# Decoder block: two attentions, gated projections, routed 32-expert layer, final norm

A Trainium2 kernel in Tile, and a series of changes to it. Each change is traced through the code, then its result is given.

The kernel normalises 256 rows, projects them with weights split into a high and a low part, runs two attentions of 8 heads, gates and merges their outputs, and adds the result to `x1`. A router then picks two of 32 experts per row; experts take their rows through one-hot matmuls in slots of 32, and a dense path handles experts with more rows. TensorE does the matmuls and transposes into PSUM, ScalarE and VectorE evacuate and split, GpSimd takes some elementwise work, and weights arrive by DMA. Large SBUF regions (`Q0`, `Q1`, `S2`, `X` and others) are tags with one slot each, reused by successive tiles, while `sg` has 4 slots and `T2` has 5. Semaphores derived from reads and writes of each tile order the engines, and a slot passes on only after every accessor of its earlier tile has finished.

## The inputs

The reference program's inputs, by name, type and shape:

~~~text
x: float32 [1, 256, 2048]
norm1_g: float32 [1, 2048]
w_in: float32 [1, 2048, 10240]
b_gates: float32 [1, 4096]
w_out_moba: float32 [1, 1024, 2048]
w_out_dil: float32 [1, 1024, 2048]
w_o: float32 [1, 2048, 2048]
norm2_g: float32 [1, 2048]
w_group: float32 [1, 2048, 4]
b_group: float32 [1, 4]
w_expert: float32 [1, 2048, 32]
b_expert: float32 [1, 32]
w_gate: float32 [1, 32, 2048, 512]
w_up: float32 [1, 32, 2048, 512]
w_down: float32 [1, 32, 512, 2048]
norm_f_g: float32 [2048]
~~~

## The kernel

This version passes the check below.

~~~python
import math
from contextlib import ExitStack
import concourse.bass as bass
import concourse.tile as tile
from concourse import mybir
from concourse.masks import make_identity
from concourse._compat import with_exitstack
F32 = mybir.dt.float32
F32R = mybir.dt.float32r
BF16 = mybir.dt.bfloat16
I32 = mybir.dt.int32
AF = mybir.ActivationFunctionType
OP = mybir.AluOpType
AX = mybir.AxisListType
P = 128
D = 2048
KT = D // P
S = 256
NT = S // P
NH = 8
HD = 128
NE = 32
NG = 4
EPG = NE // NG
CAP = 32
QUAD = P // CAP
NQ = NE // QUAD
FE = 512
EPS = 1e-6
BIG = 1e30
CH = 512
BLOCKS = ((0, 512), (512, 512), (1024, 512), (1536, 256), (1792, 256))
@with_exitstack
def decoder_block(ctx, tc, x, g1T, w_in, b_gates, w_out_m, w_out_d, w_o, g2T, g2r, wr, br,
                  w_gate, w_up, w_down, gf, out):
    nc = tc.nc
    n = 2 * NH
    slopes = [2.0 ** (-8.0 * i / n) for i in range(1, n + 1)]
    slopes_m, slopes_d = slopes[0::2], slopes[1::2]
    scale = HD ** -0.5
    reg = ctx.enter_context(tc.tile_pool(name="reg", bufs=1))
    psum = ctx.enter_context(tc.tile_pool(name="psum", bufs=1, space=bass.MemoryType.PSUM))
    def region(tag, shape, dt=F32, name=None):
        return reg.tile(shape, dt, tag=tag, name=name or tag, bufs=1)
    def t2(shape, dt=F32, name="t2"):
        return reg.tile(shape, dt, tag="T2", name=name, bufs=5)
    def sm(shape, dt=F32, name="sm", bufs=6):
        return reg.tile(shape, dt, tag="sm", name=name, bufs=bufs)
    def acc(shape, name="acc"):
        return psum.tile(shape, F32, tag="acc", name=name, bufs=4)
    def tp(shape, name="tp"):
        return psum.tile(shape, F32, tag="tp", name=name, bufs=2)
    def at(shape, name="at"):
        return psum.tile(shape, F32, tag="at", name=name, bufs=2)
    HD2 = D // 2
    xs = region("X", [P, NT, D], name="xs")
    for t in range(NT):
        for i in range(2):
            nc.sync.dma_start(xs[:, t, i * HD2:(i + 1) * HD2], x[t * P:(t + 1) * P, i * HD2:(i + 1) * HD2])
    g1s = region("g1s", [P, KT])
    nc.scalar.dma_start(g1s, g1T)
    scal = region("scal", [P, 4])
    warm, one, r2 = scal[:, 0:1], scal[:, 1:2], scal[:, 2:4]
    nc.vector.memset(one, 1.0)
    nc.scalar.activation(out=warm, in_=one, func=AF.Sqrt)
    ident = region("ident", [P, P])
    make_identity(nc, ident)
    piece_no = [0]
    split_no = [0]
    S1 = region("S", [P, 4, 2, CH], F32R, name="S1")
    def load_piece(view, small=False):
        i = piece_no[0]
        piece_no[0] += 1
        nk = 1 if small else 8
        if small and i % 3 == 2:
            t = reg.tile([P, 1, CH], F32, tag="sg", name="raw1", bufs=4)
        elif small:
            j = i // 3 * 2 + i % 3
            t = S2s[:, j % 4:j % 4 + 1]
        else:
            t = region(f"W{i % 2}", [P, 8, CH], name="raw")
        step = 2 if i == 0 else nk
        for k0 in range(0, nk, step):
            nc.sync.dma_start(t[:, k0:k0 + step], view[:, k0:k0 + step])
        return t
    def split(raw):
        i = split_no[0] % 4
        split_no[0] += 1
        hi, lo = S1[:, i, 0], S1[:, i, 1]
        nc.scalar.activation(out=hi, in_=raw, func=AF.Copy)
        nc.vector.tensor_tensor(out=lo, in0=raw, in1=hi.bitcast(F32), op=OP.subtract)
        return hi, lo
    def split_weights(view, nk, small=False):
        step = 1 if small else 8
        for k0 in range(0, nk, step):
            raw = load_piece(view[:, k0:k0 + step], small)
            for kk in range(step):
                hi, lo = split(raw[:, kk])
                yield k0 + kk, hi, lo
    def project(view, nk, lhs, name, small=False, seen=None):
        a = [acc([P, CH], name=f"{name}{t}") for t in range(NT)]
        for k, hi, lo in split_weights(view, nk, small):
            lhs_hi, lhs_lo = lhs(k)
            if seen:
                seen(hi[:, 0:1].bitcast(F32))
            for t in range(NT):
                ts_ = slice(t * P, (t + 1) * P)
                nc.tensor.matmul(a[t], lhs_hi[:, ts_], hi, start=(k == 0), stop=False)
                nc.tensor.matmul(a[t], lhs_hi[:, ts_], lo, start=False, stop=False)
                nc.tensor.matmul(a[t], lhs_lo[:, ts_], hi, start=False, stop=(k == nk - 1))
        return a
    junk = region("Q0", [P, D], name="junk")
    junk1 = region("Q1", [P, D], name="junk1")
    diag = []
    for t in range(NT):
        ss = sm([P, 3], name="ss")
        for i, cs in enumerate((slice(0, HD2), slice(HD2, HD2 + CH), slice(HD2 + CH, D))):
            if t == 0 or i == 2:
                nc.scalar.activation(out=junk[:, cs], in_=xs[:, t, cs], func=AF.Square, accum_out=ss[:, i:i + 1])
            else:
                nc.vector.scalar_tensor_tensor(out=junk1[:, cs], in0=xs[:, t, cs], scalar=1.0, in1=xs[:, t, cs],
                                               op0=OP.mult, op1=OP.mult, accum_out=ss[:, i:i + 1])
        ms = sm([P, 1], name="ms")
        nc.vector.tensor_reduce(out=ms, in_=ss, axis=AX.X, op=OP.add)
        nc.vector.tensor_scalar(ms, ms, 1.0 / D, EPS, op0=OP.mult, op1=OP.add)
        sd = sm([P, 1], name="sd")
        nc.scalar.activation(out=sd, in_=ms, func=AF.Sqrt)
        rs = sm([P, 1], name="rs")
        nc.vector.reciprocal(rs, sd)
        dg = reg.tile([P, P], F32, tag="diag", name="diag", bufs=2)
        nc.vector.tensor_scalar(dg, ident, rs, None, op0=OP.mult)
        diag.append(dg)
    hTa, hTb = region("HAa", [P, 4, 2, S], F32R, name="hTa"), region("HAb", [P, 4, 2, S], F32R, name="hTb")
    hTc = region("HB", [P, 8, 2, S], F32R, name="hTc")
    def h_both(k):
        return hTc[:, k - 8] if k >= 8 else (hTa, hTb)[k // 4][:, k % 4]
    def norm_T(k0):
        p = tp([P, 2, S])
        for j in range(2):
            k = k0 + j
            for t in range(NT):
                nc.tensor.matmul(p[:, j, t * P:(t + 1) * P], xs[:, t, k * P:(k + 1) * P], diag[t],
                                 start=True, stop=True)
        for j in range(2):
            k = k0 + j
            h = h_both(k)
            nc.scalar.activation(out=h[:, 0], in_=p[:, j], func=AF.Copy, scale=g1s[:, k:k + 1])
            nc.vector.scalar_tensor_tensor(out=h[:, 1], in0=p[:, j], scalar=g1s[:, k:k + 1],
                                           in1=h[:, 0].bitcast(F32), op0=OP.mult, op1=OP.subtract)
    def h_parts(k):
        return h_both(k)[:, 0], h_both(k)[:, 1]
    qk_m = region("Q0", [P, 2, NH, S], name="qk_m")
    mid = region("Q1", [P, 4096], name="vm_qd")
    v_m = mid[:, 0:2048].rearrange("p (t c) -> p t c", t=NT)
    qT_d = mid[:, 2048:4096].rearrange("p (h s) -> p h s", h=NH)
    kT_d = region("Q2a", [P, NH, S], name="kT_d")
    v_d = region("Q2b", [P, NT, NH * HD], name="v_d")
    oT = [region(tag, [P, NH, 2, S], F32R, name="oT" + tag) for tag in ("OA", "OB")]
    w_in_v = w_in.rearrange("(k p) c -> p k c", p=P)
    slot_no = [0]
    W3 = 3 * P
    def col_chunk(c):
        return w_in_v[:, :, c * CH:(c + 1) * CH]
    def project_T(view, nk, parts, name, ahead=None, side=0, seen=None):
        tags = (("acc", 4),) * 4 if side == 0 else (("tp", 2), ("tp", 2), ("at", 2), ("at", 2))
        a = [psum.tile([P, 2, S], F32, tag=tag, name=f"{name}{i}", bufs=n) for i, (tag, n) in enumerate(tags)]
        if ahead:
            ahead(0)
        held = []
        for k, hi, lo in split_weights(view, nk):
            if ahead and k % 2 == 0 and k + 2 < nk:
                ahead(k + 2)
            held.append((k, hi, lo))
            if seen and k == 2:
                seen(hi[:, 0:1].bitcast(F32))
            if len(held) < (2 if k >= nk - 2 else 1):
                continue
            for i in range(4):
                bs = slice(i * P, (i + 1) * P)
                for kk, hi, lo in held:
                    h2 = parts(kk)
                    nc.tensor.matmul(a[i], hi[:, bs], h2, start=(kk == 0), stop=False)
                    nc.tensor.matmul(a[i][:, 0], lo[:, bs], h2[:, 0], start=False, stop=(kk == nk - 1))
            held = []
        return a
    def heads_T(c, dst, h0, mul, ahead=None):
        a = project_T(col_chunk(c), KT, h_both, "qk", ahead)
        for h in range(4):
            o = dst[:, h0 + h]
            nc.scalar.activation(out=o, in_=a[h][:, 0], func=AF.Copy, scale=mul)
            nc.vector.scalar_tensor_tensor(out=o, in0=a[h][:, 1], scalar=mul, in1=o, op0=OP.mult, op1=OP.add)
    def values(c, dst, c0):
        a = project(col_chunk(c), KT, h_parts, "v")
        for t in range(NT):
            nc.scalar.copy(out=dst[:, t, c0:c0 + CH], in_=a[t])
    def attend(h, qT, kT, v, slope, counted, o):
        i = slot_no[0] % 4
        slot_no[0] += 1
        s, pT = slots[i], slots[4 + i]
        ps = at([P, W3], name="ps")
        nc.tensor.matmul(ps[:, 0:P], qT[:, h, 0:P], kT[:, h, 0:P], start=True, stop=True)
        nc.tensor.matmul(ps[:, P:W3], qT[:, h, P:S], kT[:, h, :], start=True, stop=True)
        nc.vector.scalar_tensor_tensor(out=s, in0=dist, scalar=-slope, in1=ps, op0=OP.mult, op1=OP.add)
        nm = sm([P, 2], name="nm")
        ls = sm([P, 2], name="ls")
        rl = sm([P, 2], name="rl")
        parts = (slice(0, P), slice(P, W3))
        for q, sl in enumerate(parts):
            nc.vector.tensor_reduce(out=nm[:, q:q + 1], in_=s[:, sl], axis=AX.X, op=OP.max, negate=True)
        for q, sl in enumerate(parts):
            if counted:
                nc.scalar.activation(out=s[:, sl], in_=s[:, sl], func=AF.Exp, bias=nm[:, q:q + 1])
                nc.vector.scalar_tensor_tensor(out=s[:, sl], in0=s[:, sl], scalar=1.0, in1=cnt[:, sl],
                                               op0=OP.mult, op1=OP.mult, accum_out=ls[:, q:q + 1])
            else:
                nc.scalar.activation(out=s[:, sl], in_=s[:, sl], func=AF.Exp, bias=nm[:, q:q + 1],
                                     accum_out=ls[:, q:q + 1])
        nc.vector.reciprocal(rl, ls)
        for q, sl in enumerate(parts):
            nc.vector.tensor_scalar(s[:, sl], s[:, sl], rl[:, q:q + 1], None, op0=OP.mult)
        pt = at([P, 3, P], name="pt")
        for j in range(3):
            nc.tensor.transpose(pt[:, j], s[:, j * P:(j + 1) * P], ident)
        nc.scalar.copy(out=pT, in_=pt.rearrange("p a b -> p (a b)"))
        po = at([P, S], name="po")
        vh = slice(h * P, (h + 1) * P)
        nc.tensor.matmul(po, v[:, 0, vh], pT[:, 0:S], start=True, stop=False)
        nc.tensor.matmul(po[:, P:S], v[:, 1, vh], pT[:, S:W3], start=False, stop=True)
        nc.scalar.activation(out=o[:, 0], in_=po, func=AF.Copy)
        nc.vector.tensor_tensor(out=o[:, 1], in0=po, in1=o[:, 0].bitcast(F32), op=OP.subtract)
    qT_m, kT_m = qk_m[:, 0], qk_m[:, 1]
    heads_T(0, qT_m, 0, scale, norm_T)
    heads_T(2, kT_m, 0, 1.0)
    atmp = region("X", [P, 4096], name="atmp")
    dist = atmp[:, 0:W3]
    cnt = atmp[:, W3:2 * W3]
    slots = [atmp[:, (2 + i) * W3:(3 + i) * W3] for i in range(8)]
    di = slots[0].bitcast(I32)
    nc.gpsimd.iota(di[:, 0:P], pattern=[[-1, P]], base=0, channel_multiplier=1)
    nc.gpsimd.iota(di[:, P:W3], pattern=[[-1, 2 * P]], base=P, channel_multiplier=1)
    nc.gpsimd.tensor_copy(out=slots[3], in_=di)
    ge = slots[1]
    nc.vector.tensor_scalar(ge, slots[3], 0.0, None, op0=OP.is_ge)
    neg = slots[2]
    nc.vector.tensor_scalar(neg, slots[3], 0.0, BIG, op0=OP.is_lt, op1=OP.mult)
    nc.vector.tensor_tensor(out=dist, in0=slots[3], in1=neg, op=OP.add)
    nc.vector.tensor_scalar(cnt, slots[3], 128.0, None, op0=OP.is_le)
    for m in (4, 16):
        ai, af = slots[4].bitcast(I32), slots[5]
        nc.vector.tensor_scalar(ai, di, m - 1, None, op0=OP.bitwise_and)
        nc.vector.tensor_copy(out=af, in_=ai)
        nc.vector.tensor_scalar(af, af, 0.0, None, op0=OP.is_equal)
        nc.vector.tensor_tensor(out=cnt, in0=cnt, in1=af, op=OP.add)
    nc.vector.tensor_tensor(out=cnt, in0=cnt, in1=ge, op=OP.mult)
    for half in range(2):
        h0 = 4 * half
        if half:
            heads_T(half, qT_m, h0, scale)
            heads_T(2 + half, kT_m, h0, 1.0)
        values(4 + half, v_m, half * CH)
        for h in range(h0, h0 + 4):
            attend(h, qT_m, kT_m, v_m, slopes_m[h], False, oT[0][:, h])
    for half in range(2):
        h0 = 4 * half
        heads_T(6 + half, qT_d, h0, scale)
        heads_T(8 + half, kT_d, h0, 1.0)
        values(10 + half, v_d, half * CH)
        for h in range(h0, h0 + 4):
            attend(h, qT_d, kT_d, v_d, slopes_d[h], True, oT[1][:, h])
    ring = ["Q2", "HA", "HB", "OA", "OB", "W1", "W0", "S", "Q1"]
    halved = {"Q2": ("Q2a", "Q2b"), "HA": ("HAa", "HAb")}
    ring_no = [0]
    pieces = []
    for e in range(NE):
        gv = w_gate[e].rearrange("(p k) f -> p k f", k=KT)
        uv = w_up[e].rearrange("(p k) f -> p k f", k=KT)
        dv = w_down[e].rearrange("(a p j) c -> p a j c", a=2, j=2)
        for half in range(2):
            pieces += [v[:, 8 * half:8 * half + 8] for v in (gv, uv)]
        if e < NE - 1:
            pieces += [dv[:, a] for a in range(2)]
        else:
            pieces.append(None)
            pieces += [dv[:, :, :, b0:b0 + w] for b0, w in BLOCKS]
    loaded = []
    def ring_fetch(after=()):
        view = pieces[ring_no[0]]
        tag = ring[ring_no[0] % len(ring)]
        ring_no[0] += 1
        if view is None:
            if tag in halved:
                loaded.append([region(g, [P, D], name="room") for g in halved[tag]])
            else:
                t = region(tag, [P, 2, D], name="room")
                loaded.append([t[:, 0], t[:, 1]])
            return
        shape = list(view.shape)
        if len(shape) == 4:
            t = region(tag, shape, name="ew")
            for a in range(2):
                nc.sync.dma_start(t[:, a], view[:, a])
            loaded.append(t)
            return
        h = shape[1] // 2
        if tag in halved:
            parts = [region(g, [P, h, shape[2]], name="ewh") for g in halved[tag]]
        else:
            t = region(tag, shape, name="ew")
            parts = [t[:, 0:h], t[:, h:]]
        if not after and tag not in halved:
            nc.sync.dma_start(t, view)
        else:
            for i in range(2):
                if after:
                    nc.gpsimd.tensor_copy(out=parts[i][:, 0, 0:1], in_=after[i])
                nc.sync.dma_start(parts[i], view[:, i * h:(i + 1) * h])
        loaded.append([parts[j // h][:, j % h] for j in range(shape[1])])
    def ring_next():
        if not loaded:
            ring_fetch()
        return loaded.pop(0)
    marks = []
    def mark(v):
        marks.append(v)
        if len(marks) == 2:
            ring_fetch(marks)
            marks.clear()
    gT_hi = region("Q0", [P, KT, S], F32R, name="gT_hi")
    gT_lo = region("Q1", [P, KT, S], F32R, name="gT_lo")
    wm_v = w_out_m.rearrange("(k p) c -> p k c", p=P)
    wd_v = w_out_d.rearrange("(k p) c -> p k c", p=P)
    bgs = region("bgs", [P, 2 * KT])
    nc.scalar.dma_start(bgs, b_gates)
    late = []
    ring_fetch()
    def flush():
        for k, m in late:
            nc.scalar.activation(out=gT_hi[:, k], in_=m, func=AF.Copy)
            nc.vector.tensor_tensor(out=gT_lo[:, k], in0=m, in1=gT_hi[:, k].bitcast(F32), op=OP.subtract)
        late.clear()
    for c in range(4):
        cs = slice(c * CH, (c + 1) * CH)
        gates = []
        for g in range(2):
            a = project_T(col_chunk(12 + 4 * g + c), KT, h_both, "g", side=g)
            flush()
            sg = [reg.tile([P, 2, S], F32, tag="sg", name="sg", bufs=4) for _ in range(2)]
            for i in range(4):
                o = sg[i // 2][:, i % 2]
                col = g * KT + 4 * c + i
                nc.scalar.copy(out=o, in_=a[i][:, 0])
                nc.vector.tensor_tensor(out=o, in0=a[i][:, 1], in1=o, op=OP.add)
                nc.scalar.activation(out=o, in_=o, func=AF.Sigmoid, bias=bgs[:, col:col + 1])
                gates.append(o)
        for g in range(2):
            a = project_T((wm_v, wd_v)[g][:, :, cs], NH, lambda k, g=g: oT[g][:, k], "y", side=g,
                          seen=mark if c == 3 else None)
            for i in range(4):
                y = t2([P, S], name="yT")
                nc.scalar.copy(out=y, in_=a[i][:, 0])
                nc.vector.tensor_tensor(out=y, in0=a[i][:, 1], in1=y, op=OP.add)
                o = gates[4 * g + i]
                nc.gpsimd.tensor_tensor(out=o, in0=y, in1=o, op=OP.mult)
                if g == 1:
                    m = gates[i]
                    k = 4 * c + i
                    nc.gpsimd.tensor_tensor(out=m, in0=m, in1=o, op=OP.add)
                    late.append((k, m))
    x1 = region("X", [P, NT, D], name="x1")
    for t in range(NT):
        nc.sync.dma_start(x1[:, t], x[t * P:(t + 1) * P, :])
    S2s = region("S2", [P, 4, CH], name="S2s")
    piece_no[0] = 3
    wo_v = w_o.rearrange("(k p) c -> p k c", p=P)
    wrs = [reg.tile([P, 8, NG + NE], F32, tag="sg", name="wrs", bufs=4) for _ in range(2)]
    for i in range(2):
        nc.scalar.dma_start(wrs[i], wr[:, 8 * i:8 * i + 8])
    g2s = region("g2s", [P, KT])
    nc.scalar.dma_start(g2s, g2T)
    g2p = region("g2p", [P, KT])
    nc.scalar.dma_start(g2p, g2r)
    brs = region("brs", [P, NG + NE])
    nc.scalar.dma_start(brs, br.to_broadcast([P, NG + NE]))
    for i in range(2):
        nc.vector.tensor_tensor(out=wrs[i], in0=wrs[i],
                                in1=g2s[:, 8 * i:8 * i + 8].unsqueeze(2).to_broadcast([P, 8, NG + NE]), op=OP.mult)
    nc.scalar.activation(out=warm, in_=gates[-1][:, 0:1], func=AF.Sqrt, scale=0.0, bias=one)
    lg = [at([P, NG + NE], name=f"lg{t}") for t in range(NT)]
    ssq = sm([P, NT, 4], name="ssq")
    flush()
    step_no = [0]
    def spread(v):
        step_no[0] += 1
        if step_no[0] % 6 == 1 and step_no[0] < 60:
            mark(v)
    for c in range(4):
        cs = slice(c * CH, (c + 1) * CH)
        a = project(wo_v[:, :, cs], KT, lambda k: (gT_hi[:, k], gT_lo[:, k]), "o", small=True, seen=spread)
        for t in range(NT):
            nc.vector.tensor_tensor(out=x1[:, t, cs], in0=a[t], in1=x1[:, t, cs], op=OP.add)
        for t in range(NT):
            sq = t2([P, CH], name="sq")
            nc.scalar.activation(out=sq, in_=x1[:, t, cs], func=AF.Square, accum_out=ssq[:, t, c:c + 1])
        for t in range(NT):
            p = tp([P, 4, P])
            for j in range(4):
                nc.tensor.transpose(p[:, j], x1[:, t, c * CH + j * P:c * CH + (j + 1) * P], ident)
            xT = t2([P, 4, P], name="xT")
            if c == 3 and t == 1:
                nc.scalar.copy(out=xT, in_=p)
            else:
                nc.vector.tensor_copy(out=xT, in_=p)
            for j in range(4):
                k = 4 * c + j
                nc.tensor.matmul(lg[t], xT[:, j], wrs[k // 8][:, k % 8], start=(k == 0), stop=(k == KT - 1))
    mss = sm([P, NT], name="mss")
    nc.vector.tensor_reduce(out=mss, in_=ssq, axis=AX.X, op=OP.add)
    nc.vector.tensor_scalar(mss, mss, 1.0 / D, EPS, op0=OP.mult, op1=OP.add)
    nc.scalar.activation(out=mss, in_=mss, func=AF.Sqrt)
    nc.vector.reciprocal(r2, mss)
    rt = t2([P, CH], name="rt")
    rt_at = [0]
    def rtile(*shape):
        size = math.prod(shape)
        v = rt[:, rt_at[0]:rt_at[0] + size]
        rt_at[0] += size
        assert rt_at[0] <= CH
        if len(shape) == 2:
            v = v.rearrange("p (a b) -> p a b", a=shape[0])
        elif len(shape) == 3:
            v = v.rearrange("p (a b c) -> p a b c", a=shape[0], b=shape[1])
        return v
    L = rtile(NT, NG + NE)
    for t in range(NT):
        nc.vector.scalar_tensor_tensor(out=L[:, t], in0=lg[t], scalar=r2[:, t:t + 1], in1=brs,
                                       op0=OP.mult, op1=OP.add)
    desc = region("desc", [P, NE])
    nc.gpsimd.iota(desc, pattern=[[-1, NE]], base=NE, channel_multiplier=0,
                   allow_small_or_imprecise_dtypes=True)
    asc = region("asc", [P, CAP])
    nc.gpsimd.iota(asc, pattern=[[1, CAP]], base=1, channel_multiplier=0,
                   allow_small_or_imprecise_dtypes=True)
    tri = region("tri", [P, P], BF16)
    nc.gpsimd.memset(tri, 1.0)
    nc.gpsimd.affine_select(out=tri, in_=tri, compare_op=OP.is_gt, fill=0.0, base=0,
                            pattern=[[1, P]], channel_multiplier=-1)
    ones = region("ones", [P, P], BF16)
    nc.gpsimd.memset(ones, 1.0)
    def argmax(vals, width, onehot, m):
        nc.vector.tensor_reduce(out=m, in_=vals, axis=AX.X, op=OP.max)
        nc.vector.tensor_tensor(out=onehot, in0=vals, in1=m.unsqueeze(2).to_broadcast([P, NT, width]),
                                op=OP.is_equal)
        nc.vector.tensor_tensor(out=onehot, in0=onehot,
                                in1=desc[:, 0:width].unsqueeze(1).to_broadcast([P, NT, width]), op=OP.mult)
        f = rtile(NT)
        nc.vector.tensor_reduce(out=f, in_=onehot, axis=AX.X, op=OP.max)
        nc.vector.tensor_tensor(out=onehot, in0=onehot, in1=f.unsqueeze(2).to_broadcast([P, NT, width]),
                                op=OP.is_equal)
    lgr = L[:, :, 0:NG]
    ler = L[:, :, NG:NG + NE]
    gsel = rtile(NT, NG)
    gm = rtile(NT)
    argmax(lgr, NG, gsel, gm)
    ge_ = rtile(NT, NG)
    nc.vector.tensor_tensor(out=ge_, in0=lgr, in1=gm.unsqueeze(2).to_broadcast([P, NT, NG]), op=OP.subtract)
    nc.scalar.activation(out=ge_, in_=ge_, func=AF.Exp)
    x1p = region("Q0", [P, NT, KT, P], name="x1p")
    for t in range(NT):
        for i in range(2):
            nc.scalar.copy(out=x1p[:, t, :, 64 * i:64 * i + 64].rearrange("q k p -> q p k"),
                           in_=x1[:, t, HD2 * i:HD2 * (i + 1)].rearrange("q (p k) -> q p k", k=KT))
    gp = rtile(NT)
    nc.vector.tensor_reduce(out=gp, in_=ge_, axis=AX.X, op=OP.add)
    nc.vector.tensor_scalar(gsel, gsel, 1.0, BIG, op0=OP.subtract, op1=OP.mult)
    le = rtile(NT, NE)
    nc.vector.tensor_tensor(out=le.rearrange("p t (g e) -> p (t g) e", g=NG),
                            in0=ler.rearrange("p t (g e) -> p t g e", g=NG),
                            in1=gsel.unsqueeze(3).to_broadcast([P, NT, NG, EPG]), op=OP.add)
    oh1, oh2 = rtile(NT, NE), rtile(NT, NE)
    m1, m2 = rtile(NT), rtile(NT)
    argmax(le, NE, oh1, m1)
    nc.vector.scalar_tensor_tensor(out=le, in0=oh1, scalar=-2.0 * BIG, in1=le, op0=OP.mult, op1=OP.add)
    argmax(le, NE, oh2, m2)
    e2 = rtile(NT)
    nc.vector.tensor_tensor(out=e2, in0=m2, in1=m1, op=OP.subtract)
    nc.scalar.activation(out=e2, in_=e2, func=AF.Exp)
    den = rtile(NT)
    nc.vector.scalar_tensor_tensor(out=den, in0=e2, scalar=1.0, in1=gp, op0=OP.add, op1=OP.mult)
    w1 = rtile(NT)
    nc.vector.reciprocal(w1, den)
    w2 = rtile(NT)
    nc.vector.tensor_tensor(out=w2, in0=w1, in1=e2, op=OP.mult)
    held = region("held", [P, 2, NT, NE], name="held")
    r1, wt = held[:, 0], held[:, 1]
    rw = t2([P, CH], name="rw")
    M = rw[:, 0:32].bitcast(BF16).rearrange("p (t e) -> p t e", t=NT)
    nc.vector.tensor_tensor(out=M, in0=oh1, in1=oh2, op=OP.add)
    rank = [tp([P, NE], name=f"rank{t}") for t in range(NT)]
    nc.tensor.matmul(rank[0], tri, M[:, 0], start=True, stop=True)
    nc.tensor.matmul(rank[1], ones, M[:, 0], start=True, stop=False)
    nc.tensor.matmul(rank[1], tri, M[:, 1], start=False, stop=True)
    for t in range(NT):
        nc.vector.scalar_tensor_tensor(out=r1[:, t], in0=rank[t], scalar=1.0, in1=M[:, t],
                                       op0=OP.add, op1=OP.mult)
    tmp = rw[:, 192:256].rearrange("p (t e) -> p t e", t=NT)
    for t in range(NT):
        nc.vector.tensor_tensor(out=wt[:, t], in0=oh1[:, t], in1=w1[:, t:t + 1].to_broadcast([P, NE]), op=OP.mult)
        nc.vector.tensor_tensor(out=tmp[:, t], in0=oh2[:, t], in1=w2[:, t:t + 1].to_broadcast([P, NE]), op=OP.mult)
    nc.vector.tensor_tensor(out=wt, in0=wt, in1=tmp, op=OP.add)
    wov = region("wov", [P, NE, NT])
    nc.vector.scalar_tensor_tensor(out=wov.rearrange("p e t -> p t e"), in0=r1, scalar=float(CAP), in1=wt,
                                   op0=OP.is_gt, op1=OP.mult)
    pcnt = tp([P, NE], name="pcnt")
    nc.tensor.matmul(pcnt, ones, M[:, 0], start=True, stop=False)
    nc.tensor.matmul(pcnt, ones, M[:, 1], start=False, stop=True)
    counts = region("counts", [P, NE + 1], I32)
    cmax = sm([P, 1], name="cmax")
    nc.vector.tensor_reduce(out=cmax, in_=pcnt, axis=AX.X, op=OP.max)
    nc.vector.tensor_copy(out=counts[:, 0:NE], in_=pcnt)
    nc.vector.tensor_copy(out=counts[:, NE:NE + 1], in_=cmax)
    xq = region("S2", [P, 2, 8, P], name="xq")
    def onehots(q):
        es = slice(q * QUAD, (q + 1) * QUAD)
        og, ows = [], []
        for t in range(NT):
            o = t2([P, 3, QUAD, CAP], name="oh")
            nc.vector.tensor_tensor(out=o[:, 0], in0=r1[:, t, es].unsqueeze(2).to_broadcast([P, QUAD, CAP]),
                                    in1=asc.unsqueeze(1).to_broadcast([P, QUAD, CAP]), op=OP.is_equal)
            nc.vector.tensor_scalar(o[:, 1], o[:, 0], r2[:, t:t + 1], None, op0=OP.mult)
            nc.vector.tensor_tensor(out=o[:, 2], in0=o[:, 0],
                                    in1=wt[:, t, es].unsqueeze(2).to_broadcast([P, QUAD, CAP]), op=OP.mult)
            og.append(o[:, 1].rearrange("p e s -> p (e s)"))
            ows.append(o[:, 2])
        return og, ows
    def slots_T(ows):
        owT = reg.tile([P, S], F32, tag="owT", name="owT", bufs=2)
        p = tp([P, S])
        for t in range(NT):
            nc.tensor.transpose(p[:, t * P:(t + 1) * P], ows[t].rearrange("p e s -> p (e s)"), ident)
        nc.vector.tensor_copy(out=owT, in_=p)
        return owT
    def gather(og, k0):
        p = tp([P, 4, P])
        for j in range(4):
            for t in range(NT):
                nc.tensor.matmul(p[:, j], x1p[:, t, k0 + j], og[t], start=(t == 0), stop=(t == NT - 1))
        for j in range(4):
            k = k0 + j
            nc.scalar.activation(out=xq[:, k // 8, k % 8], in_=p[:, j], func=AF.Copy, scale=g2p[:, k:k + 1])
    def hidden(e, og=None):
        s0 = (e % QUAD) * CAP
        gu = at([P, S], name="gu")
        if og:
            gather(og, 0)
        for half in range(2):
            gw = ring_next()
            uw = ring_next()
            for j in range(8):
                k = 8 * half + j
                if og and j % 4 == 0 and k + 4 < KT:
                    gather(og, k + 4)
                lhsT = xq[:, half, j, s0:s0 + CAP]
                for c, rhs in enumerate((gw[j][:, 0:S], gw[j][:, S:FE], uw[j][:, 0:S], uw[j][:, S:FE])):
                    nc.tensor.matmul(gu[c * CAP:(c + 1) * CAP], lhsT, rhs, start=(k == 0), stop=(k == KT - 1))
        sil = t2([P, S], name="sil")
        nc.scalar.activation(out=sil[64:128], in_=gu[0:64], func=AF.Silu)
        hh = t2([P, S], name="hh")
        nc.vector.tensor_tensor(out=hh[64:128], in0=gu[64:128], in1=sil[64:128], op=OP.mult)
        ph = tp([P, 2, 64])
        hv = hh[64:128].rearrange("q (p j) -> q j p", j=2)
        for j in range(2):
            nc.tensor.transpose(ph[:, j], hv[:, j], ident[64:128, 64:128])
        hTe = t2([P, 2, 2, CAP], name="hTe")
        nc.vector.tensor_copy(out=hTe, in_=ph.rearrange("p j (a s) -> p j a s", a=2))
        return hTe
    def expert(e, y, og):
        s0 = (e % QUAD) * CAP
        hTe = hidden(e, og)
        py = acc([P, CH], name="py")
        for a in range(2):
            dw = ring_next()
            for j in range(2):
                for c in range(4):
                    nc.tensor.matmul(py[c * CAP:(c + 1) * CAP], hTe[:, j, a], dw[j][:, c * CH:(c + 1) * CH],
                                     start=(a == 0 and j == 0), stop=(a == 1 and j == 1))
        for c in range(4):
            src, dst = py[c * CAP:(c + 1) * CAP], y[c][s0:s0 + CAP]
            if c % 2:
                nc.vector.tensor_copy(out=dst, in_=src)
            else:
                nc.scalar.copy(out=dst, in_=src)
    def combine(owT, yc, b0, w):
        cs = slice(b0, b0 + w)
        for t in range(NT):
            p = acc([P, CH], name="pc")[:, 0:w]
            nc.tensor.matmul(p, owT[:, t * P:(t + 1) * P], yc, start=True, stop=True)
            nc.vector.tensor_tensor(out=x1[:, t, cs], in0=p, in1=x1[:, t, cs], op=OP.add)
    for q in range(NQ):
        og, ows = onehots(q)
        owT = None
        y = [reg.tile([P, CH], F32, tag="sg", name="y", bufs=4) for _ in range(4)]
        if q == NQ - 1:
            for c in range(4):
                nc.gpsimd.memset(y[c][P - CAP:P], 0.0)
        for e in range(q * QUAD, (q + 1) * QUAD):
            if e < NE - 1:
                expert(e, y, og if e % QUAD == 0 else None)
            if e % QUAD == 0:
                owT = slots_T(ows)
                if q == NQ - 1:
                    last = []
                    for t in range(NT):
                        o = t2([P, QUAD, CAP], name="ol")
                        nc.vector.tensor_copy(out=o, in_=ows[t][:, QUAD - 1:QUAD].to_broadcast([P, QUAD, CAP]))
                        last.append(o)
                    owl = slots_T(last)
            if e == min(NE - 2, (q + 1) * QUAD - 1):
                for c in range(4):
                    combine(owT, y[c], c * CH, CH)
    hTe = hidden(NE - 1)
    gfs, gfr = ring_next()
    nc.sync.dma_start(gfr[0:1], gf)
    nc.gpsimd.partition_broadcast(gfs, gfr[0:1])
    sf = region("bgs", [P, NT, len(BLOCKS)], name="sf")
    nc.scalar.activation(out=warm, in_=hTe[:, 0, 0, 0:1], func=AF.Sqrt, scale=0.0, bias=one)
    def last_down(b):
        w = BLOCKS[b][1]
        dw = ring_next()
        py = acc([P, CH], name="py")[:, 0:w]
        for i in range(4):
            nc.tensor.matmul(py[i * CAP:(i + 1) * CAP], hTe[:, i % 2, i // 2], dw[:, i // 2, i % 2],
                             start=True, stop=True)
        yl = t2([P, CH], name="yl")[:, 0:w]
        nc.scalar.copy(out=yl, in_=py)
        return yl
    def square_sums(b):
        b0, w = BLOCKS[b]
        cs = slice(b0, b0 + w)
        for t in range(NT):
            sq = t2([P, CH], name="sq")[:, 0:w]
            nc.scalar.activation(out=sq, in_=x1[:, t, cs], func=AF.Square, accum_out=sf[:, t, b:b + 1])
    def scale_g(b, eng):
        b0, w = BLOCKS[b]
        cs = slice(b0, b0 + w)
        for t in range(NT):
            eng.tensor_tensor(out=xg[:, t, cs], in0=x1[:, t, cs], in1=gfs[:, cs], op=OP.mult)
    def norm_out():
        rfs = []
        for t in range(NT):
            mf = sm([P, 1], name="mf")
            nc.vector.tensor_reduce(out=mf, in_=sf[:, t], axis=AX.X, op=OP.add)
            nc.vector.tensor_scalar(mf, mf, 1.0 / D, EPS, op0=OP.mult, op1=OP.add)
            nc.scalar.activation(out=mf, in_=mf, func=AF.Sqrt)
            rf = sm([P, 1], name="rf")
            nc.vector.reciprocal(rf, mf)
            rfs.append(rf)
        for t in range(NT):
            rf = rfs[t]
            for c in range(4):
                cs = slice(c * CH, (c + 1) * CH)
                if c == 3:
                    nc.vector.scalar_tensor_tensor(out=xg[:, t, cs], in0=x1[:, t, cs], scalar=rf, in1=gfs[:, cs],
                                                   op0=OP.mult, op1=OP.mult)
                elif t == 0:
                    nc.vector.tensor_scalar(xg[:, t, cs], xg[:, t, cs], rf, None, op0=OP.mult)
                else:
                    nc.scalar.activation(out=xg[:, t, cs], in_=xg[:, t, cs], func=AF.Copy, scale=rf)
                nc.sync.dma_start(out[t * P:(t + 1) * P, cs], xg[:, t, cs])
    xg = region(ring[len(pieces) % len(ring)], [P, NT, D], name="xg")
    yl = last_down(0)
    for b in range(len(BLOCKS)):
        nxt = last_down(b + 1) if b + 1 < len(BLOCKS) else None
        combine(owl, yl, *BLOCKS[b])
        square_sums(b)
        if b < 3:
            scale_g(b, nc.gpsimd)
        yl = nxt
    norm_out()
    def dense_expert(e, dg):
        gv = w_gate[bass.ds(e, 1)].rearrange("o (p k) f -> p (o k) f", k=KT)
        uv = w_up[bass.ds(e, 1)].rearrange("o (p k) f -> p (o k) f", k=KT)
        dv = w_down[bass.ds(e, 1)].rearrange("o (i p) c -> p (o i) c", p=P)
        hid = []
        for fh in range(2):
            fs = slice(fh * S, (fh + 1) * S)
            a = [acc([P, S], name="da") for _ in range(4)]
            for k in range(KT):
                w = t2([P, 2, S], name="dw")
                nc.sync.dma_start(w[:, 0], gv[:, k, fs])
                nc.sync.dma_start(w[:, 1], uv[:, k, fs])
                p = tp([P, S])
                for t in range(NT):
                    nc.tensor.matmul(p[:, t * P:(t + 1) * P], x1p[:, t, k], dg[t], start=True, stop=True)
                hk = t2([P, S], name="hk")
                nc.scalar.activation(out=hk, in_=p, func=AF.Copy, scale=g2p[:, k:k + 1])
                for i in range(4):
                    nc.tensor.matmul(a[i], w[:, i // 2, (i % 2) * P:(i % 2 + 1) * P], hk,
                                     start=(k == 0), stop=(k == KT - 1))
            hh = reg.tile([P, 2, S], F32, tag="sg", name="dh", bufs=4)
            for j in range(2):
                sil = t2([P, S], name="dsil")
                nc.scalar.activation(out=sil, in_=a[j], func=AF.Silu)
                nc.vector.tensor_tensor(out=hh[:, j], in0=a[2 + j], in1=sil, op=OP.mult)
                hid.append(hh[:, j])
        wcol = sm([P, 1, NT], name="wcol")
        nc.vector.tensor_copy(out=wcol, in_=wov[:, bass.ds(e, 1), :])
        for c in range(4):
            cs = slice(c * CH, (c + 1) * CH)
            a = [acc([P, CH], name="dy") for _ in range(NT)]
            for i in range(4):
                w = t2([P, CH], name="dd")
                nc.sync.dma_start(w, dv[:, i, cs])
                for t in range(NT):
                    nc.tensor.matmul(a[t], hid[i][:, t * P:(t + 1) * P], w, start=(i == 0), stop=(i == 3))
            for t in range(NT):
                nc.vector.scalar_tensor_tensor(out=x1[:, t, cs], in0=a[t], scalar=wcol[:, 0, t:t + 1],
                                               in1=x1[:, t, cs], op0=OP.mult, op1=OP.add)
    most = nc.values_load(counts[0:1, NE:NE + 1], min_val=0, max_val=S)
    with tc.If(most > CAP):
        dg2 = []
        for t in range(NT):
            dg = reg.tile([P, P], F32, tag="diag", name="diag2", bufs=2)
            nc.vector.tensor_scalar(dg, ident, r2[:, t:t + 1], None, op0=OP.mult)
            dg2.append(dg)
        with tc.For_i(0, NE) as ei:
            many = nc.values_load(counts[0:1, bass.ds(ei, 1)], min_val=0, max_val=S)
            with tc.If(many > CAP):
                dense_expert(ei, dg2)
        for b in range(len(BLOCKS)):
            square_sums(b)
            if b < 3:
                scale_g(b, nc.vector)
        norm_out()
def kernel(x, norm1_g, w_in, b_gates, w_out_moba, w_out_dil, w_o, norm2_g, w_group, b_group,
           w_expert, b_expert, w_gate, w_up, w_down, norm_f_g):
    import numpy as np
    import concourse.bacc as bacc
    from concourse.bass_utils import run_bass_kernel_spmd
    arr = lambda a: np.ascontiguousarray(np.asarray(a))
    wr = np.concatenate([arr(w_group)[0], arr(w_expert)[0]], axis=1)
    arrays = {
        "x": arr(x)[0],
        "g1T": arr(arr(norm1_g).reshape(KT, P).T),
        "w_in": arr(w_in)[0],
        "b_gates": arr(arr(b_gates).reshape(2 * KT, P).T),
        "w_out_m": arr(w_out_moba)[0],
        "w_out_d": arr(w_out_dil)[0],
        "w_o": arr(w_o)[0],
        "g2T": arr(arr(norm2_g).reshape(KT, P).T),
        "g2r": arr(norm2_g).reshape(P, KT),
        "wr": arr(wr.reshape(KT, P, NG + NE).transpose(1, 0, 2)),
        "br": np.concatenate([arr(b_group), arr(b_expert)], axis=1),
        "w_gate": arr(w_gate)[0],
        "w_up": arr(w_up)[0],
        "w_down": arr(w_down)[0],
        "gf": arr(norm_f_g)[None],
    }
    nc = bacc.Bacc("TRN2", target_bir_lowering=False, num_devices=1)
    args = [nc.dram_tensor(f"in_{k}", v.shape, mybir.dt.from_np(v.dtype), kind="ExternalInput").ap()
            for k, v in arrays.items()]
    o = nc.dram_tensor("out_0", (S, D), F32, kind="ExternalOutput").ap()
    with tile.TileContext(nc) as tc:
        decoder_block(tc, *args, o)
    r = run_bass_kernel_spmd(nc, [{f"in_{k}": v for k, v in arrays.items()}], core_ids=[0])
    return r.results[0]["out_0"][None]
~~~

## The check

Each version is built for the chip and then run in the instruction-level simulator with its race detector on. The run must end, and the outputs must be finite and agree with the reference within bounds. A version can fail by a data race (a PSUM bank conflict among them), a semaphore race, a deadlock, NaN or inf, wrong values, a read of memory that it has not written, or a refusal by the build. The simulator fills memory that was never written with NaN and refuses most reads of bytes that still belong to an earlier tile. Tile gives a tile its slot at its first write; tiles of one tag take their slots in the order in which the code first writes them, while other ready work may be reordered; a deadlock over slots is found when the kernel is built.

## Change 1, to the kernel above

~~~diff
--- before.py
+++ after.py
@@ -67,19 +67,20 @@
     make_identity(nc, ident)
     piece_no = [0]
     split_no = [0]
+    small_no = [0]
     S1 = region("S", [P, 4, 2, CH], F32R, name="S1")
     def load_piece(view, small=False):
         i = piece_no[0]
         piece_no[0] += 1
         nk = 1 if small else 8
-        if small and i % 3 == 2:
+        if small and i >= 4 and i % 3 == 0:
             t = reg.tile([P, 1, CH], F32, tag="sg", name="raw1", bufs=4)
         elif small:
-            j = i // 3 * 2 + i % 3
-            t = S2s[:, j % 4:j % 4 + 1]
+            t = S2s[:, small_no[0] % 4][:, None]
+            small_no[0] += 1
         else:
             t = region(f"W{i % 2}", [P, 8, CH], name="raw")
-        step = 2 if i == 0 else nk
+        step = 2 if i == 0 and not small else nk
         for k0 in range(0, nk, step):
             nc.sync.dma_start(t[:, k0:k0 + step], view[:, k0:k0 + step])
         return t
@@ -384,7 +385,6 @@
     for i in range(2):
         nc.vector.tensor_tensor(out=wrs[i], in0=wrs[i],
                                 in1=g2s[:, 8 * i:8 * i + 8].unsqueeze(2).to_broadcast([P, 8, NG + NE]), op=OP.mult)
-    nc.scalar.activation(out=warm, in_=gates[-1][:, 0:1], func=AF.Sqrt, scale=0.0, bias=one)
     lg = [at([P, NG + NE], name=f"lg{t}") for t in range(NT)]
     ssq = sm([P, NT, 4], name="ssq")
     flush()
~~~

The change has `load_piece` place small pieces in `S2s` by a new counter `small_no`, sends another subset of them to `raw1`, and removes the `AF.Sqrt` activation into `warm` before `flush()`. Two things are to be checked: whether each reused slice of `S2s` is overwritten only after `split` has read its earlier piece, and whether `wrs` and `raw1` can always obtain their `sg` slots.

`piece_no[0] = 3` precedes the loop, so the 64 small pieces carry `i` = 3 to 66. The test `i >= 4 and i % 3 == 0` sends 21 of them (6, 9, ..., 66) to `raw1`; the other 43 take `S2s` slices 0 to 3 in turn by `small_no`. Small pieces are loaded and split one by one, so both reads in `split` (the ScalarE copy into `hi`, the VectorE subtraction into `lo`) stand in the code before the DMA that reuses the slice four counts later. That DMA writes the bytes they read, so it waits for both.

Tag `sg` has 4 slots, all held by the `gates` tiles of `c` = 3. The pair of `g` = 1 ends with the GpSimd `OP.add`, the pair of `g` = 0 with `flush()`; neither needs `wrs` or `raw1`. `wrs[0]` keeps one slot until the `lg` matmuls of `k` = 7, `wrs[1]` another until those of `k` = 15. `raw1` rotates on the rest, at least two, each freed by its own `split`. The removed activation wrote only `warm`, which no line reads.

Verdict: it passes the check.

Result: the version passed the check.

## Change 2, to the kernel above

~~~diff
--- before.py
+++ after.py
@@ -465,10 +465,11 @@
     nc.vector.tensor_tensor(out=ge_, in0=lgr, in1=gm.unsqueeze(2).to_broadcast([P, NT, NG]), op=OP.subtract)
     nc.scalar.activation(out=ge_, in_=ge_, func=AF.Exp)
     x1p = region("Q0", [P, NT, KT, P], name="x1p")
-    for t in range(NT):
-        for i in range(2):
-            nc.scalar.copy(out=x1p[:, t, :, 64 * i:64 * i + 64].rearrange("q k p -> q p k"),
-                           in_=x1[:, t, HD2 * i:HD2 * (i + 1)].rearrange("q (p k) -> q p k", k=KT))
+    for c in range(4):
+        for t in range(NT):
+            (nc.scalar.copy if c > 1 else nc.gpsimd.tensor_copy)(
+                out=x1p[:, t, :, 32 * c:32 * c + 32].rearrange("q k p -> q p k"),
+                in_=x1[:, t, c * CH:(c + 1) * CH].rearrange("q (p k) -> q p k", k=KT))
     gp = rtile(NT)
     nc.vector.tensor_reduce(out=gp, in_=ge_, axis=AX.X, op=OP.add)
     nc.vector.tensor_scalar(gsel, gsel, 1.0, BIG, op0=OP.subtract, op1=OP.mult)
~~~

The change fills `x1p` in eight copies of `CH` columns instead of four of `HD2`, the first four on `nc.gpsimd` and the rest on `nc.scalar`. Two things are to be checked: whether the `32 * c` slices of `x1p` receive the same elements of `x1` as before, and whether the copies on both engines are ordered after the last reads of `gT_hi` in `Q0`.

In the replaced lines column `p * KT + k` of `x1[:, t]` goes to `x1p[:, t, k, p]`, with 64 values of `p` per copy. Now `CH` = 512 columns hold 512 / 16 = 32 values of `p`. Chunk `c` starts at column 512c = 32c * 16, so its first `p` is 32c, the start of the slice `32 * c:32 * c + 32`. Four chunks give 128 values of `p` for each `k` and `t`, under the same mapping. Both tiles lie in SBUF, which GpSimd can read and write.

Tag `Q0` has one slot, held by `gT_hi`. Its release depends on every accessor, including the `project` matmuls on `lhs_hi[:, ts_]` at `c` = 3, `k` = 15. `x1p` takes the slot at its first write, a GpSimd copy of chunk 0. That chunk of `x1` is complete before `c` = 3, yet the copy still waits for the release. The ScalarE copies write the same tile, which has this slot only after the release. The `gather` matmuls read `x1p` and wait for both engines' copies.

Verdict: it passes the check.

Result: the version passed the check.

## Change 3, on top of change 1

~~~diff
--- before.py
+++ after.py
@@ -371,7 +371,7 @@
     for t in range(NT):
         nc.sync.dma_start(x1[:, t], x[t * P:(t + 1) * P, :])
     S2s = region("S2", [P, 4, CH], name="S2s")
-    piece_no[0] = 3
+    piece_no[0] = 0
     wo_v = w_o.rearrange("(k p) c -> p k c", p=P)
     wrs = [reg.tile([P, 8, NG + NE], F32, tag="sg", name="wrs", bufs=4) for _ in range(2)]
     for i in range(2):
@@ -465,10 +465,11 @@
     nc.vector.tensor_tensor(out=ge_, in0=lgr, in1=gm.unsqueeze(2).to_broadcast([P, NT, NG]), op=OP.subtract)
     nc.scalar.activation(out=ge_, in_=ge_, func=AF.Exp)
     x1p = region("Q0", [P, NT, KT, P], name="x1p")
-    for t in range(NT):
-        for i in range(2):
-            nc.scalar.copy(out=x1p[:, t, :, 64 * i:64 * i + 64].rearrange("q k p -> q p k"),
-                           in_=x1[:, t, HD2 * i:HD2 * (i + 1)].rearrange("q (p k) -> q p k", k=KT))
+    for c in range(4):
+        for t in range(NT):
+            (nc.scalar.copy if c > 1 else nc.gpsimd.tensor_copy)(
+                out=x1p[:, t, :, 32 * c:32 * c + 32].rearrange("q k p -> q p k"),
+                in_=x1[:, t, c * CH:(c + 1) * CH].rearrange("q (p k) -> q p k", k=KT))
     gp = rtile(NT)
     nc.vector.tensor_reduce(out=gp, in_=ge_, axis=AX.X, op=OP.add)
     nc.vector.tensor_scalar(gsel, gsel, 1.0, BIG, op0=OP.subtract, op1=OP.mult)
@@ -502,6 +503,17 @@
     for t in range(NT):
         nc.vector.scalar_tensor_tensor(out=r1[:, t], in0=rank[t], scalar=1.0, in1=M[:, t],
                                        op0=OP.add, op1=OP.mult)
+    def onehots(q):
+        es = slice(q * QUAD, (q + 1) * QUAD)
+        ohs = []
+        for t in range(NT):
+            o = t2([P, 3, QUAD, CAP], name="oh")
+            nc.vector.tensor_tensor(out=o[:, 0], in0=r1[:, t, es].unsqueeze(2).to_broadcast([P, QUAD, CAP]),
+                                    in1=asc.unsqueeze(1).to_broadcast([P, QUAD, CAP]), op=OP.is_equal)
+            nc.vector.tensor_scalar(o[:, 1], o[:, 0], r2[:, t:t + 1], None, op0=OP.mult)
+            ohs.append(o)
+        return ohs
+    ohs = onehots(0)
     tmp = rw[:, 192:256].rearrange("p (t e) -> p t e", t=NT)
     for t in range(NT):
         nc.vector.tensor_tensor(out=wt[:, t], in0=oh1[:, t], in1=w1[:, t:t + 1].to_broadcast([P, NE]), op=OP.mult)
@@ -519,19 +531,12 @@
     nc.vector.tensor_copy(out=counts[:, 0:NE], in_=pcnt)
     nc.vector.tensor_copy(out=counts[:, NE:NE + 1], in_=cmax)
     xq = region("S2", [P, 2, 8, P], name="xq")
-    def onehots(q):
+    def weigh(q, ohs):
         es = slice(q * QUAD, (q + 1) * QUAD)
-        og, ows = [], []
-        for t in range(NT):
-            o = t2([P, 3, QUAD, CAP], name="oh")
-            nc.vector.tensor_tensor(out=o[:, 0], in0=r1[:, t, es].unsqueeze(2).to_broadcast([P, QUAD, CAP]),
-                                    in1=asc.unsqueeze(1).to_broadcast([P, QUAD, CAP]), op=OP.is_equal)
-            nc.vector.tensor_scalar(o[:, 1], o[:, 0], r2[:, t:t + 1], None, op0=OP.mult)
-            nc.vector.tensor_tensor(out=o[:, 2], in0=o[:, 0],
+        for t in range(NT):
+            nc.vector.tensor_tensor(out=ohs[t][:, 2], in0=ohs[t][:, 0],
                                     in1=wt[:, t, es].unsqueeze(2).to_broadcast([P, QUAD, CAP]), op=OP.mult)
-            og.append(o[:, 1].rearrange("p e s -> p (e s)"))
-            ows.append(o[:, 2])
-        return og, ows
+        return [o[:, 2] for o in ohs]
     def slots_T(ows):
         owT = reg.tile([P, S], F32, tag="owT", name="owT", bufs=2)
         p = tp([P, S])
@@ -596,7 +601,9 @@
             nc.tensor.matmul(p, owT[:, t * P:(t + 1) * P], yc, start=True, stop=True)
             nc.vector.tensor_tensor(out=x1[:, t, cs], in0=p, in1=x1[:, t, cs], op=OP.add)
     for q in range(NQ):
-        og, ows = onehots(q)
+        if q:
+            ohs = onehots(q)
+        og = [o[:, 1].rearrange("p e s -> p (e s)") for o in ohs]
         owT = None
         y = [reg.tile([P, CH], F32, tag="sg", name="y", bufs=4) for _ in range(4)]
         if q == NQ - 1:
@@ -606,6 +613,7 @@
             if e < NE - 1:
                 expert(e, y, og if e % QUAD == 0 else None)
             if e % QUAD == 0:
+                ows = weigh(q, ohs)
                 owT = slots_T(ows)
                 if q == NQ - 1:
                     last = []
~~~

The change restarts `piece_no` at 0, splits the `x1p` copies between `nc.gpsimd` and `nc.scalar`, calls `onehots(0)` before `wt` is computed, and moves the weighting into `weigh`, after each group's first expert. Two things are to be checked: whether the five `T2` slots suffice for `rt`, `rw`, `ohs` and the expert tiles in first-write order, and whether `ohs[t][:, 2]` is written before `slots_T` reads it.

The first writes in `T2` after the `sq` and `xT` tiles are `rt`, `rw`, `ohs[0]`, `ohs[1]`, then `sil`, `hh` and `hTe` of expert 0. If the first four are still held, `sil` takes the fifth slot. `rt` ends with the products into `wt` and `tmp`; `rw` ends with the `wt` addition and the two `pcnt` matmuls. None of these waits for an expert tile, so `hh` and `hTe` get slots. From there each group's `ohs` holds two until its last reads at the group's first expert, and the others serve `sil`, `hh` and `hTe`, freed by the product, the transposes and the `py` matmuls. At `q` = 7 the two `ol` tiles need two slots, which the release of `sil` and `hh` provides.

`onehots` fills `o[:, 0]` and `o[:, 1]`, and `gather` reads only `o[:, 1]` through `og`. `weigh` writes `ohs[t][:, 2]` for both `t` from `wt`, which is complete above the loop over `q`. `owT = slots_T(ows)` follows, so its transposes wait for that write, as do the `ol` copies. With `piece_no` at 0, `and not small` keeps `step` at 1.

Verdict: it passes the check.

Result: the version passed the check.

## Change 4, on top of change 3

~~~diff
--- before.py
+++ after.py
@@ -388,6 +388,7 @@
     lg = [at([P, NG + NE], name=f"lg{t}") for t in range(NT)]
     ssq = sm([P, NT, 4], name="ssq")
     flush()
+    nc.scalar.activation(out=warm, in_=gT_hi[:, KT - 1, 0:1].bitcast(F32), func=AF.Sqrt, scale=0.0, bias=one)
     step_no = [0]
     def spread(v):
         step_no[0] += 1
~~~

The change adds, right after `flush()`, an `AF.Sqrt` activation into `warm` that reads `gT_hi[:, KT - 1, 0:1]` with scale 0.0 and bias `one`. Two things are to be checked: whether the element of `gT_hi` it reads has been written by then, and whether this further reader of `Q0` finishes before `x1p` takes over that region.

After chunk `c` = 3, `late` holds the pairs for `k` = 12 to 15. The `flush()` directly above the added line walks them, and its fourth step writes `gT_hi[:, 15]` with `AF.Copy` over all 256 columns. The added activation reads column 0 of row `KT - 1` = 15. It stands after that write in the code, so a read-after-write dependency holds it until the bytes are there. By the formula on the page "ScalarE: Activation LUTs" of the Trainium skill it yields Sqrt(0.0 * x + 1.0) = 1. The result goes to column 0 of `scal`; `one` is column 1 and `r2` columns 2 and 3, so neither changes.

Tag `Q0` has one slot, and the release of `gT_hi` depends on all its accessors: the instructions of `flush()`, the `project` matmuls and now this activation. The first write of `x1p`, the GpSimd copy of chunk 0, takes the slot only after that release. The activation needs `gT_hi[:, 15]`, `one` and the earlier write of `warm`, and nothing of `x1p`, so the wait ends and no circle forms.

Verdict: it passes the check.

Result: the version passed the check.

## Change 5, on top of change 3

~~~diff
--- before.py
+++ after.py
@@ -388,6 +388,7 @@
     lg = [at([P, NG + NE], name=f"lg{t}") for t in range(NT)]
     ssq = sm([P, NT, 4], name="ssq")
     flush()
+    nc.scalar.activation(out=warm, in_=gT_hi[:, KT - 1, 0:1].bitcast(F32), func=AF.Sqrt, scale=0.0, bias=one)
     step_no = [0]
     def spread(v):
         step_no[0] += 1
@@ -465,11 +466,10 @@
     nc.vector.tensor_tensor(out=ge_, in0=lgr, in1=gm.unsqueeze(2).to_broadcast([P, NT, NG]), op=OP.subtract)
     nc.scalar.activation(out=ge_, in_=ge_, func=AF.Exp)
     x1p = region("Q0", [P, NT, KT, P], name="x1p")
-    for c in range(4):
-        for t in range(NT):
-            (nc.scalar.copy if c > 1 else nc.gpsimd.tensor_copy)(
-                out=x1p[:, t, :, 32 * c:32 * c + 32].rearrange("q k p -> q p k"),
-                in_=x1[:, t, c * CH:(c + 1) * CH].rearrange("q (p k) -> q p k", k=KT))
+    for t in range(NT):
+        for i in range(2):
+            nc.scalar.copy(out=x1p[:, t, :, 64 * i:64 * i + 64].rearrange("q k p -> q p k"),
+                           in_=x1[:, t, HD2 * i:HD2 * (i + 1)].rearrange("q (p k) -> q p k", k=KT))
     gp = rtile(NT)
     nc.vector.tensor_reduce(out=gp, in_=ge_, axis=AX.X, op=OP.add)
     nc.vector.tensor_scalar(gsel, gsel, 1.0, BIG, op0=OP.subtract, op1=OP.mult)
~~~

The change adds an `AF.Sqrt` activation into `warm` after `flush()`, reading `gT_hi[:, KT - 1, 0:1]`, and fills `x1p` with four `nc.scalar.copy` calls instead of eight copies on two engines. Two things are to be checked: whether the four copies cover every element of `x1p` that `gather` reads, and whether `gT_hi[:, KT - 1, 0:1]` has been written before the activation reads it.

The loops run `t` = 0, 1 and `i` = 0, 1. Each copy takes `HD2` = 1024 columns of `x1[:, t]` as 64 values of `p` by `KT` = 16 values of `k`, and writes `x1p[:, t, :, 64 * i:64 * i + 64]`. Four copies make 4 * 1024 = 4096 elements per partition, which is 2 * 16 * 128, the whole tile. Column `p * 16 + k` still lands at `x1p[:, t, k, p]`, the mapping of the version it starts from. `gather` is called with `k0` = 0, 4, 8 and 12, so it reads `k` = 0 to 15, all written; its matmuls wait for the ScalarE copies.

`late` holds `k` = 12 to 15 after chunk `c` = 3. `flush()` writes all 256 columns of `gT_hi[:, 15]` in its fourth step, and the activation that reads column 0 of that row is the next line. The read-after-write dependency orders the two. The activation is also an accessor of `gT_hi`, so the one slot of `Q0` passes to `x1p` only after it has finished, and it needs nothing from `x1p`.

Verdict: it passes the check.

Result: the version passed the check.

## Change 6, on top of change 1

~~~diff
--- before.py
+++ after.py
@@ -371,7 +371,7 @@
     for t in range(NT):
         nc.sync.dma_start(x1[:, t], x[t * P:(t + 1) * P, :])
     S2s = region("S2", [P, 4, CH], name="S2s")
-    piece_no[0] = 3
+    piece_no[0] = 0
     wo_v = w_o.rearrange("(k p) c -> p k c", p=P)
     wrs = [reg.tile([P, 8, NG + NE], F32, tag="sg", name="wrs", bufs=4) for _ in range(2)]
     for i in range(2):
@@ -385,9 +385,11 @@
     for i in range(2):
         nc.vector.tensor_tensor(out=wrs[i], in0=wrs[i],
                                 in1=g2s[:, 8 * i:8 * i + 8].unsqueeze(2).to_broadcast([P, 8, NG + NE]), op=OP.mult)
+    nc.scalar.activation(out=warm, in_=gT_hi[:, KT - 1, 0:1].bitcast(F32), func=AF.Sqrt, scale=0.0, bias=one)
     lg = [at([P, NG + NE], name=f"lg{t}") for t in range(NT)]
     ssq = sm([P, NT, 4], name="ssq")
     flush()
+    nc.scalar.activation(out=warm, in_=gT_hi[:, KT - 1, 0:1].bitcast(F32), func=AF.Sqrt, scale=0.0, bias=one)
     step_no = [0]
     def spread(v):
         step_no[0] += 1
~~~

The change restarts `piece_no` at 0 and adds two `AF.Sqrt` activations into `warm`, one before and one after `flush()`, both reading `gT_hi[:, KT - 1, 0:1]`. Two things are to be checked: whether `gT_hi[:, KT - 1, 0:1]` has been written at each of the two reads, and whether `load_piece` numbered from 0 still gives every small piece a one-row transfer into a free buffer.

`late` is filled with `k = 4 * c + i` at the end of each chunk and emptied by the next `flush()`. Within the loop those calls write `gT_hi` rows 0 to 3, 4 to 7 and 8 to 11, at `c` = 1, 2 and 3. Rows 12 to 15 are still in `late` when the loop ends, and the call after `ssq` writes them. The second new activation follows that call and reads a written row. The first stands above it: row `KT - 1` = 15 has no earlier write, and the coming write has to wait for this read. It therefore reads unwritten bytes of `gT_hi`.

The small pieces carry `i` = 0 to 63. `nk` is 1, and `and not small` keeps `step` at 1 for `i` = 0. `raw1` takes 20 pieces (6, 9, ..., 63) and `S2s` 44, each reuse waiting for the reads in `split`. This place holds.

The first activation alone breaks the check. A chip would multiply a leftover value by 0.0 into `warm`, which no line reads, so only the simulator's rule is violated.

Verdict: it reads memory that it has not written, or goes out of bounds.

Result: the version read memory that it had not written, or went out of bounds.

~~~text
RuntimeError: Attempt to read data for sbuf tensor gT_hi_2558 (id: 105) accessed memory that's uninitialized
~~~
